# A change to a kernel

A Trainium2 kernel in raw Bass for eight cores. Each change is traced through the code before it is run; then its result is given, and at the end why.

## The inputs

From the reference program:

~~~python
D_MODEL = 2048
BATCH = 8
SEQ = 2048
DEPTH = 1
D_MIX = D_MODEL
ROPE_THETA = 10000.0
RMS_EPS = 1e-6
NEG_INF = -1e30
TINY = 1e-30
Q_BLOCK = 128
WIDTH_A = D_MIX // 2
HEAD_DIM_A = 128
N_HEADS_A = WIDTH_A // HEAD_DIM_A
N_KV_A = 2
GROUP_A = N_HEADS_A // N_KV_A
KV_A = N_KV_A * HEAD_DIM_A
CMP_BLOCK = 32
CMP_STRIDE = 16
CMP_HIDDEN = 256
SEL_BLOCK = 64
SEL_TOPK = 16
SEL_Q_CHUNK = 32
WIN_A = 512
FORCE_SCORE = 1e4
WIDTH_B = D_MIX - WIDTH_A
HEAD_DIM_B = 64
N_HEADS_B = WIDTH_B // HEAD_DIM_B
N_KV_B = 2
GROUP_B = N_HEADS_B // N_KV_B
KV_B = N_KV_B * HEAD_DIM_B
WIN_B = 128
IN_SIZES = (WIDTH_A, KV_A, KV_A, KV_A, KV_A, KV_A, KV_A, WIDTH_A, 3 * N_HEADS_A,
            WIDTH_B, KV_B, KV_B, WIDTH_B)
D_IN = 2 * WIDTH_A + 6 * KV_A + 3 * N_HEADS_A + 2 * WIDTH_B + 2 * KV_B
def setup_inputs(seed: int = 0) -> dict:
    key = jax.random.key(seed)
    ks = jax.random.split(key, 12)
    def nrm(k, shape, scale):
        return jax.random.normal(k, shape, jnp.float32) * scale
    flat_in = CMP_BLOCK * HEAD_DIM_A
    return {
        'x': nrm(ks[0], (BATCH, SEQ, D_MODEL), 1.0),
        'w_in': nrm(ks[1], (DEPTH, D_MODEL, D_IN), D_MODEL ** -0.5),
        'cmp_k_w1': nrm(ks[2], (DEPTH, flat_in, CMP_HIDDEN), flat_in ** -0.5),
        'cmp_k_w2': nrm(ks[3], (DEPTH, CMP_HIDDEN, HEAD_DIM_A), CMP_HIDDEN ** -0.5),
        'cmp_v_w1': nrm(ks[4], (DEPTH, flat_in, CMP_HIDDEN), flat_in ** -0.5),
        'cmp_v_w2': nrm(ks[5], (DEPTH, CMP_HIDDEN, HEAD_DIM_A), CMP_HIDDEN ** -0.5),
        'cmp_k_pos': nrm(ks[6], (DEPTH, CMP_BLOCK, HEAD_DIM_A), 0.1),
        'cmp_v_pos': nrm(ks[7], (DEPTH, CMP_BLOCK, HEAD_DIM_A), 0.1),
        'sinks': nrm(ks[8], (DEPTH, N_HEADS_B), 1.0),
        'w_out': nrm(ks[9], (DEPTH, D_MIX, D_MODEL), D_MIX ** -0.5),
        'norm_g': 1.0 + nrm(ks[10], (DEPTH, D_MODEL), 0.01),
        'final_g': 1.0 + nrm(ks[11], (D_MODEL,), 0.01),
    }
~~~

## The kernel

This version passes the check below. Parts that the changes do not touch are left out, as marked.

~~~python
import math
from contextlib import ExitStack
import numpy as np
import ml_dtypes
import concourse.bass as bass
import concourse.mybir as mybir
from concourse.bass_utils import run_bass_kernel_spmd
F32 = mybir.dt.float32
BF16 = mybir.dt.bfloat16
ALU = mybir.AluOpType
ACTF = mybir.ActivationFunctionType
S = 2048
D = 2048
NT = 16
NQG = 4
RMS_EPS = 1e-6
TINY = 1e-30
NEGBIG = -30000.0
def flat(ap3):
    return ap3.rearrange("p a b -> p (a b)")
def bc_mid(ap2d, n):
    a = ap2d.ap
    return bass.AP(ap2d.tensor, ap2d.offset, [list(a[0]), [0, n]] + [list(x) for x in a[1:]])
def bc_last(ap2d, n):
    a = ap2d.ap
    return bass.AP(ap2d.tensor, ap2d.offset, [list(x) for x in a] + [[0, n]])
def _consts():
    bf = ml_dtypes.bfloat16
    c = {}
    pos = np.arange(S, dtype=np.float32)
    def tab(d):
        inv = (np.float32(10000.0) ** (-(np.arange(0, d, 2, dtype=np.float32)) / np.float32(d))).astype(np.float32)
        ang = (pos[:, None] * inv[None, :]).astype(np.float32)
        return np.cos(ang).astype(np.float32), np.sin(ang).astype(np.float32)
    cA, sA = tab(128)
    cB, sB = tab(64)
    c["ropeA"] = np.ascontiguousarray(np.concatenate([cA, -sA, sA], axis=1).reshape(NT, 128, 192))
    c["ropeB"] = np.ascontiguousarray(np.concatenate([cB, -sB, sB], axis=1).reshape(NT, 128, 96))
    c["ident"] = np.eye(128, dtype=np.float32).astype(bf)
    cs = np.arange(127) * 16
    js = np.arange(32) * 64
    ov = ((cs[:, None] < js[None, :] + 64) & (cs[:, None] + 32 > js[None, :])).astype(np.float32)
    ovp = np.zeros((128, 32), np.float32)
    ovp[:127] = ov
    c["overlap"] = ovp.astype(bf)
    es = (np.arange(S)[None, :] // 64 == np.arange(32)[:, None]).astype(np.float32)
    esp = np.zeros((128, S), np.float32)
    esp[:32] = es
    c["esel"] = esp.astype(bf)
    t = np.arange(S)[:, None]
    j = np.arange(32)[None, :]
    cur = t // 64
    forced = (j == 0) | (j == cur) | (j == cur - 1)
    valid = (j * 64) <= t
    vmask = (valid & ~forced).astype(np.float32)
    cconst = np.where(forced, 1e4, np.where(valid, 0.0, -1.0)).astype(np.float32)
    sc = np.stack([vmask, cconst], axis=1)
    c["selc"] = np.ascontiguousarray(sc.reshape(NT, 128, 64))
    return c
def _tiled(w):
    return np.ascontiguousarray(w.reshape(16, 128, w.shape[1]).transpose(1, 0, 2))
def _weight_blocks(w_in):
    sizes = (1024, 256, 256, 256, 256, 256, 256, 1024, 24, 1024, 128, 128, 1024)
    offs = np.cumsum((0,) + sizes)
    names = ["qa", "kca", "vca", "ksa", "vsa", "kwa", "vwa", "za", "ga", "qb", "kb", "vb", "zb"]
    c = {n: w_in[:, offs[i]:offs[i + 1]] for i, n in enumerate(names)}
    cat = [
        [c["kca"], c["ksa"][:, :128], c["kwa"][:, :128]],
        [c["vca"], c["vsa"][:, :128], c["vwa"][:, :128]],
        [c["qa"][:, :512]],
        [c["ksa"][:, 128:], c["kwa"][:, 128:], c["vsa"][:, 128:], c["vwa"][:, 128:]],
        [c["qa"][:, 512:]],
        [c["qb"][:, :512]],
        [c["qb"][:, 512:]],
        [c["za"][:, :512]],
        [c["za"][:, 512:]],
        [c["zb"][:, :512]],
        [c["zb"][:, 512:]],
    ]
    big = np.stack([_tiled(np.concatenate(x, axis=1)) for x in cat])
    return big, _tiled(np.concatenate([c["kb"], c["vb"]], axis=1)), _tiled(c["ga"])
class Prog:
    pass
KC_KS_KW, VC_VS_VW, QA0, K1_V1, QA1, QB0, QB1, ZA0, ZA1, ZB0, ZB1, KB_VB, GATES = range(13)
WIDTH = [512] * 11 + [256, 24]
ROPED = (KC_KS_KW, QA0, K1_V1, QA1, QB0, QB1, KB_VB)
GATED = (ZA0, ZA1, ZB0, ZB1)
CHUNKS = {KC_KS_KW: 4, VC_VS_VW: 2, QA0: 4, K1_V1: 2, QA1: 4, QB0: 4, QB1: 4, ZA0: 4, ZA1: 4, ZB0: 4, ZB1: 4,
          KB_VB: 2, GATES: 0}
BANKS = (2, 0, 1)
LA = 4
NPX = 6
NKR = 4
NRT = 6
LB = 2
EARLY = (KC_KS_KW, VC_VS_VW)
N_EARLY = 2 * NT
class Blk:
    pass
class Unit:
    pass
class Step:
    pass
class Order:
    def __init__(self):
        self.items = []
        self.blocks = []
        self.c = dict(n=0, j=0, r=0, rd=0, ra=0, kd=0, ka=0)
        self.bank_of = {}
        self.turned_in = {}
        self.nbt_in = {}
        self.n_nbt = 0
        self.held = []
        self.rot = 0
    def add(self, *item):
        self.items.append(item)
    def block(self, bid, tt, bank):
        c = self.c
        b = Blk()
        b.bid, b.tt, b.bank, b.w = bid, tt, bank, WIDTH[bid]
        b.prev = self.bank_of.get(bank)
        b.kt0 = self.turned_in.get(bank, 0)
        b.nbt0 = self.nbt_in.get(bank, 0)
        self.bank_of[bank] = b
        b.n, b.j, b.r, b.kd0, b.rd0 = c["n"], c["j"], c["r"], c["kd"], c["rd"]
        c["n"] += 1
        if bid in ROPED:
            c["r"] += 1
            c["rd"] += 1
            c["kd"] += 2 if bid == KB_VB else 1
        if bid in GATED:
            c["rd"] += 1
            c["kd"] += 1
        if bid == VC_VS_VW:
            c["ka"] += 1
        if bid in (VC_VS_VW, GATES) or bid in GATED:
            c["ra"] += 1
        if CHUNKS[bid]:
            c["j"] += 1
        b.rd, b.ra, b.kd, b.ka = c["rd"], c["ra"], c["kd"], c["ka"]
        if bid in EARLY:
            b.tbank = 4 if b.j % 2 else 7
            b.tfree = max(0, b.j - 1)
            self.turned_in[b.tbank] = c["j"]
        self.blocks.append(b)
        return b
    def dense(self, bid, tt):
        b = self.block(bid, tt, BANKS[self.rot % 3])
        self.rot += 1
        self.add("mm", b, 0, 16)
        if bid in EARLY:
            self.held.append(b)
        elif bid != GATES:
            self.add("kt", b)
        if self.held and (bid not in EARLY or len(self.held) > 2):
            self.add("kt", self.held.pop(0))
Q_SEL = {2: 0, 3: 1}
def steps_a(u):
    Q = u.Q
    if u.br == 0:
        return [(0, 0, 512, "cmp")]
    out = []
    if u.br == 2:
        for r in range(-4, 4):
            kt = 4 * Q + r
            if kt >= 0:
                out.append((kt, 0, (r + 5) * 128, (r + 4, "atri")) if r < 0 else (kt, r * 128, 512, (r, "tri")))
    else:
        for kt in range(0, 4 * Q + 4):
            r = kt - 4 * Q
            out.append((kt, 0, 512, None) if r < 0 else (kt, r * 128, 512, (r, "tri")))
    return out
def plan_a():
    groups = [(k, Q) for k in range(2) for Q in range(NQG)]
    longs, inside = [], {}
    for n in range(len(groups)):
        for g, br in ((0, 2), (1, 2), (2, 2), (0, 1), (3, 2), (1, 1), (2, 1), (3, 1)):
            longs.append((n, g, br))
    for i, (n, g, br) in enumerate(longs):
        if br == 1 and n + 1 < len(groups):
            inside[i + 1] = (n + 1, g, 0)
    inside[0], inside[1] = (0, 2, 0), (0, 3, 0)
    units = []
    seq = []
    def unit(n, g, br, pair):
        u = Unit()
        u.k, u.Q = groups[n]
        u.g, u.br, u.pair = g, br, pair
        u.h = 4 * u.k + g
        u.steps = []
        u.sel = (u.k * 2 + Q_SEL[u.Q]) if (br == 0 and g == 3 and u.Q >= 2) else None
        units.append(u)
        sl = steps_a(u)
        for si, (kt, lo, hi, mk) in enumerate(sl):
            s = Step()
            s.u, s.kt, s.lo, s.hi, s.mk = u, kt, lo, hi, mk
            s.first, s.last = si == 0, si == len(sl) - 1
            u.steps.append(s)
        return u
    seq += unit(0, 0, 0, 0).steps + unit(0, 1, 0, 1).steps
    for i, (n, g, br) in enumerate(longs):
        st = unit(n, g, br, i % 2).steps
        if i in inside:
            m = len(st) // 2
            st = st[:m] + unit(*inside[i], (i + 1) % 2).steps + st[m:]
        seq += st
    return units, seq
def plan_b():
    units, steps = [], []
    for i in range(8):
        for H in range(8):
            u = Unit()
            u.i, u.H, u.kvb = i, H, i // 4
            u.pair = len(units) % 2
            s = Step()
            s.u, s.first, s.last, s.mk = u, True, True, "band"
            u.steps = [s]
            units.append(u)
            steps.append(s)
    return units, steps
AU, ASTEP = plan_a()
NA = len(ASTEP)
BU, BSTEP = plan_b()
NU = len(AU) + len(BU)
def number(steps):
    f = mp = fin = 0
    last_of_pair = {}
    for s in steps:
        s.f = f
        f += 1
        if s.mk is not None:
            mp += 1
        s.mp = mp
        u = s.u
        if s.first:
            u.before = last_of_pair.get(u.pair)
            last_of_pair[u.pair] = u
        if s.last:
            fin += 1
            u.fin = fin
number(ASTEP + BSTEP)
def merge(o, head, steps, segments, la):
    cur = None
    f0 = steps[0].f
# ... lines 245 to 248 left out
    def left_out(u):
        free = bank if cur is None else 9 - bank
        o.n_nbt += 1
        o.add("nbt", u, free, o.bank_of[free])
        o.nbt_in[free] = o.n_nbt
# ... lines 254 to 278 left out
    def flush():
        while cur is not None or seg["todo"]:
            piece(16)
    for i in range(len(steps) + la):
        if seg is not None and i > seg["last"]:
            flush()
            seg = None
        if seg is None and segs and i >= segs[0][0]:
            first, last, blocks, before = segs.pop(0)
            seg = dict(last=last, todo=list(blocks), before=before, done=0, credit=0.0,
                       rate=16.0 * (len(blocks) - (i == 0)) / (last - first + 1))
            if i == 0:
                piece(16)
# ... lines 292 to 295 left out
            found = i + 8
        if search is not None and i == found:
            o.add("topk", search)
            search = None
        if f0 + i in NBT_AT:
            bias = NBT_AT[f0 + i]
        if f0 + i in NBT_BY and bias is not None:
            piece(16 if cur is None else 16 - cur[1])
        if i < len(steps):
            o.add("s", steps[i])
        if seg is not None:
            seg["credit"] += seg["rate"]
        if i < la and head == "attn_b":
            piece(6)
        if i >= la:
            s = steps[i - la]
            if seg is not None and seg["credit"] >= 1:
                piece(min(6, int(seg["credit"]) + 2) if head == "attn_b" else min(4, int(seg["credit"])))
            o.add("v", s)
    if seg is not None:
        flush()
    o.rot = 1
NBT_AT, NBT_BY, TOPK_AT = {}, set(), {}
for _u in AU:
    if _u.sel is not None:
        _w = [v for v in AU if v.br == 1 and v.k == _u.k and v.Q == _u.Q and v.g == 0][0]
        NBT_AT[_w.steps[0].f - 7] = _u
        NBT_BY.add(_w.steps[0].f - 3)
        TOPK_AT[_u.steps[0].f + LA + 1] = _u
K1_STEP = [s for s in ASTEP if s.u.k == 1 and s.u.br != 0][0].f
def plan_order():
    o = Order()
    for nm in ("w0", "w1"):
        o.add("load", nm)
    o.add("xs", 0)
    o.add("xm", 0)
    o.add("prep", 0)
    o.add("xs", 1)
    o.add("xm", 1)
    o.add("prep", 1)
    o.add("xs", 2)
    for t in range(NT):
        if t + 2 < NT:
            o.add("xm", t + 2)
        o.dense(KC_KS_KW, t)
        if t + 3 < NT:
            o.add("xs", t + 3)
        if t == 5:
            for tt in range(6):
                o.dense(VC_VS_VW, tt)
        elif t > 5:
            o.dense(VC_VS_VW, t)
        if t == 6:
            o.add("load", "w2")
            o.add("load", "ga")
        if t + 2 < NT:
            o.add("prep", t + 2)
    o.add("load", "w1k")
    o.add("load", "w1v")
    for t in range(NT):
        o.dense(QA0, t)
        o.dense(GATES, t)
        if t == 10:
            o.add("hid", 0)
            o.add("load", "w3")
        if t == 11:
            o.add("hid", 1)
            o.add("load", "w4")
        if t == 13:
            o.add("cout", 0)
            o.add("cout", 1)
    merge(o, "attn_a", ASTEP, [(0, K1_STEP - 1, [(K1_V1, t) for t in range(NT)] + [(QA1, t) for t in range(NT)],
                      {17: [("load", "w_kbvb")]}),
                     (K1_STEP, NA + LA - 1, [(KB_VB, t) for t in range(NT)] + [(ZA0, t) for t in range(NT)],
                      {0: [("load", "w_za0")], 17: [("load", "w_qb0")]})], LA)
    o.add("load", "w_qb1")
    for t in range(NT):
        o.dense(QB0, t)
    o.add("load", "w_za1")
    h = len(BSTEP) // 2
    merge(o, "attn_b", BSTEP, [(0, h - 1, [(QB1, t) for t in range(NT)], {}),
                     (h, len(BSTEP) + LB - 1, [(ZA1, t) for t in range(NT)], {0: [("load", "w_zb0")]})], LB)
    o.add("load", "w_zb1")
    for t in range(NT):
        o.dense(ZB0, t)
    o.add("load", "wo3")
    for t in range(NT):
        o.dense(ZB1, t)
        if t in (4, 8, 12):
            o.add("load", "wo%d" % (t // 4 - 1))
    return o
ORDER = plan_order()
BLOCKS = ORDER.blocks
NB = len(BLOCKS)
BY_J = {b.j: b for b in BLOCKS if b.bid != GATES}
def wait_turned(e, p, b):
    for j in range(max(0, b.j - N_EARLY - 1), b.j - N_EARLY + 1):
        e.wait_ge(p.d_kt[j % 2], 16 * (j // 2 + 1))
def wait_kr_free(e, p, b):
    if b.j >= NKR + N_EARLY:
        wait_turned(e, p, BY_J[b.j - NKR])
    elif b.j >= NKR:
        e.wait_ge(p.pe_kt, b.j - NKR + 1)
def blk_of(bid, tt):
    return [b for b in BLOCKS if b.bid == bid and b.tt == tt][0]
R0, R1, QAW = "R0", "R1", "QAW"
SPACE = {KC_KS_KW: R0, VC_VS_VW: R1, QA0: QAW, K1_V1: R0, QA1: R1, KB_VB: R0, ZA0: R1, QB0: R0, QB1: R1, ZA1: R0,
         ZB0: R1, ZB1: R0}
LANDED = {KC_KS_KW: 1, VC_VS_VW: 1, QA0: 1, K1_V1: 3, QA1: 3, KB_VB: 4, ZA0: 4, QB0: 5, QB1: 5, ZA1: 6, ZB0: 6,
          ZB1: 7}
def alloc(nc, ctx):
    p = Prog()
    p.nc = nc
    def din(name, shape, dt=F32):
        return nc.dram_tensor(name, list(shape), dt, kind="ExternalInput").ap()
    p.x_d = din("x", [S, D])
    p.wb_d = din("w_big", [11, 128, 16, 512])
    p.wkb_d = din("w_kbvb", [128, 16, 256])
    p.wga_d = din("w_ga", [128, 16, 24])
    p.wo_d = din("w_out", [4, 128, 16, 512])
    p.cw1_d = din("cmp_w1", [2, 128, 32, 256])
    p.cw2_d = din("cmp_w2", [2, 128, 2, 128])
    p.pos_d = din("pos_t", [2, 128, 32])
    p.sinks_d = din("sinks_bc", [128, 16])
    p.gcol_d = din("g_col", [128, 16])
    p.fg_d = din("fg_bc", [128, 16, 128])
    p.ropeA_d = din("ropeA", [NT, 128, 192])
    p.ropeB_d = din("ropeB", [NT, 128, 96])
    p.ident_d = din("ident", [128, 128], BF16)
    p.overlap_d = din("overlap", [128, 32], BF16)
    p.esel_d = din("esel", [128, S], BF16)
    p.selc_d = din("selc", [NT, 128, 64])
    p.out_d = nc.dram_tensor("out", [S, D], F32, kind="ExternalOutput").ap()
    def sb(name, shape, dt):
        return ctx.enter_context(nc.sbuf_tensor(name, list(shape), dt))
    def sem(name):
        return ctx.enter_context(nc.semaphore(name))
    p.HT = sb("HT", [128, 16, S], BF16)
    p.WO = [p.HT[:, :, 512 * i:512 * (i + 1)] for i in range(3)]
    p.FG = p.HT[:, :, 1536:1792].bitcast(F32)
    p.QYA = sb("QYA", [128, 8, S], BF16)
    lo = flat(p.QYA[:, 0:4, :])
    p.HB = [lo[:, 0:2048], lo[:, 2048:4096]]
    p.QAW = flat(p.QYA[:, 4:8, :]).rearrange("p (k c) -> p k c", k=16)
    KV = [sb(f"KV{k}", [128, 8224], BF16) for k in range(2)]
    p.KA = [KV[k][:, 0:4096].rearrange("p (b t) -> p b t", b=2) for k in range(2)]
    p.VS = [KV[k][:, 4096:6160].rearrange("p (t d) -> p t d", t=NT) for k in range(2)]
    p.VW = [KV[k][:, 6160:8224].rearrange("p (t d) -> p t d", t=NT) for k in range(2)]
    p.KB = KV[0][:, 0:4096].rearrange("p (k t) -> p k t", k=2)
    p.QB = [KV[1][:, 0:8192].rearrange("p (c t) -> p c t", c=4)]
    xs_in = KV[1][:, 0:8192].bitcast(F32)
    p.XIN = [xs_in[:, 0:2048], xs_in[:, 2048:4096], lo[:, 4096:8192].bitcast(F32)]
    p.R0 = sb("R0", [128, 8192], BF16)
    p.R1 = sb("R1", [128, 8192], BF16)
    xo0 = KV[0][:, 0:8192].bitcast(F32)
    xo1 = p.R0[:].bitcast(F32)
    p.XO = [xo0[:, 0:2048], xo0[:, 2048:4096], xo1[:, 0:2048], xo1[:, 2048:4096]]
    p.WO.append(p.R1[:].rearrange("p (k c) -> p k c", k=16))
    p.VB = sb("VB", [128, NT, 2, 65], BF16)
    U = sb("U", [128, 8320], BF16)
    p.CX = [U[:, 4160 * i:4160 * (i + 1)].rearrange("p (h m c) -> p h m c", h=2, m=16) for i in range(2)]
    p.ACC = [U[:, g * 1024:(g + 1) * 1024].bitcast(F32).rearrange("p (t d) -> p t d", t=4) for g in range(4)]
    p.ESEL = U[:, 5120:7168]
    p.SELB = U[:, 7168:8192].rearrange("p (s t) -> p s t", s=2)
    p.QB.append(U[:, 0:8192].rearrange("p (c t) -> p c t", c=4))
    px = sb("px", [128, NPX * 512], BF16)
    p.PX = [px[:, i * 512:(i + 1) * 512] for i in range(NPX)]
    p.PXB = [px[:, i * 1024:(i + 1) * 1024] for i in range(3)]
    p.JUNK = px[:, 0:2048]
    p.HID = px[:, 0:1016].rearrange("p (v j h c) -> p v j h c", v=2, j=2, h=2)
    kr = sb("kr", [128, NKR * 512], BF16)
    p.KR = [kr[:, i * 512:(i + 1) * 512] for i in range(NKR)]
    p.TA = sb("ta", [128, 512], F32)[:]
    p.TB = sb("tb", [128, 512], F32)[:]
    p.RT = [sb(f"rt{i}", [128, 192], F32) for i in range(NRT)]
    p.IDENT = sb("ident_s", [128, 128], BF16)
    p.GAW = sb("gaw", [128, 16, 24], BF16)
    p.GATES = sb("gates", [128, NT, 24], F32)
    p.KCT = sb("kct", [128, 2, 128], BF16)
    p.VCX = sb("vcx", [128, 2, 168], BF16)
    p.W2 = sb("w2", [128, 2, 2, 128], BF16)
    p.POS = sb("pos", [128, 2, 32], F32)
    p.GCOL = sb("gcol", [128, 16], F32)
    p.BIAS = sb("bias", [128, 4], F32)
    p.RSTD = sb("rstd", [128, NT], F32)
    p.SS = sb("ss", [128, NT], F32)
    p.SS2 = sb("ss2", [128, NT], F32)
    p.SSQ = sb("ssq", [128, 4], F32)
    p.RS2 = sb("rs2", [128, NT], F32)
    p.EPS_T = sb("eps_t", [128, 1], F32)
    p.ESINK = sb("esink", [128, 16], F32)
    p.SELCQ = sb("selcq", [128, 4, 64], F32)
    p.PSEL = sb("psel", [128, 4, 32], F32)
    p.SCO = sb("sco", [128, 4, 32], F32)
    p.SC2 = U[:, 4096:4352].bitcast(F32).rearrange("p (t j) -> p t j", t=4)
    p.RGATES = U[:, 4352:5120].bitcast(F32).rearrange("p (t c) -> p t c", t=NT)
    p.M8 = U[:, 8192:8256].bitcast(F32).rearrange("p (t j) -> p t j", t=4)
    p.M8b = U[:, 8256:8320].bitcast(F32).rearrange("p (t j) -> p t j", t=4)
    p.NB = sb("nb", [128, 4, 32], BF16)
    p.RD = sb("rd", [128, 8], F32)
    p.RD2 = sb("rd2", [128, 8], F32)
    p.GW = sb("gw", [128, 4], F32)
    p.TMPS = sb("tmps", [128, 4, 32], F32)
    p.SPACE = {R0: p.R0[:], R1: p.R1[:], QAW: flat(p.QAW)}
    p.SC = [ctx.enter_context(nc.psum_tensor(f"sc{i}", [128, 1024], F32)) for i in range(1)]
    b2 = ctx.enter_context(nc.psum_tensor("bk2", [128, 512], F32))
    p.PVT = [ctx.enter_context(nc.psum_tensor(f"pvt{i}", [128, 1024], F32)) for i in range(2)]
    b7 = ctx.enter_context(nc.psum_tensor("bk7", [128, 512], F32))
    p.BK = [p.SC[0][:, 0:512], p.SC[0][:, 512:1024], b2[:], p.PVT[0][:, 0:512], p.PVT[0][:, 512:1024],
            p.PVT[1][:, 0:512], p.PVT[1][:, 512:1024], b7[:]]
    p.BKb = [b.bitcast(BF16) for b in p.BK]
    p.PVBANK = [(3, 4), (5, 6)]
    p.SCB = [p.SC[0][:], p.PVT[0][:]]
    p.d_x = [sem(f"d_x{i}") for i in range(3)]
    p.d_xo = [sem(f"d_xo{i}") for i in range(4)]
    p.d_rt = [sem(f"d_rt{i}") for i in range(NRT)]
    p.d_c1, p.d_c2, p.d_ov, p.d_fg, p.d_selc = sem("d_c1"), sem("d_c2"), sem("d_ov"), sem("d_fg"), sem("d_selc")
    p.d_esel = sem("d_esel")
    p.d_w = {R0: sem("d_wr0"), R1: sem("d_wr1"), QAW: sem("d_wqa")}
    p.d_kt = [sem("d_kt0"), sem("d_kt1")]
    p.d_ga, p.d_w2 = sem("d_ga"), sem("d_w2")
    p.d_wo = [sem(f"d_wo{i}") for i in range(3)]
    p.d_out = [sem(f"d_out{i}") for i in range(4)]
    p.pe_tr, p.pe_pm, p.pe_kt, p.pe_hid, p.pe_cout = sem("pe_tr"), sem("pe_pm"), sem("pe_kt"), sem("pe_hid"), sem("pe_cout")
    p.pe_s, p.pe_pv, p.pe_nbt, p.pe_o = sem("pe_s"), sem("pe_pv"), sem("pe_nbt"), sem("pe_o")
    p.act_sq, p.act_ss, p.act_hb = sem("act_sq"), sem("act_ss"), sem("act_hb")
    p.act_pm, p.act_kr, p.act_kt, p.act_hid, p.act_cmp = (sem("act_pm"), sem("act_kr"), sem("act_kt"), sem("act_hid"),
                                                        sem("act_cmp"))
    p.act_p, p.act_selb, p.act_sink, p.act_s2 = sem("act_p"), sem("act_selb"), sem("act_sink"), sem("act_s2")
    p.dve_init, p.dve_rstd, p.dve_ht, p.dve_bias = sem("dve_init"), sem("dve_rstd"), sem("dve_ht"), sem("dve_bias")
    p.dve_pm, p.dve_kr, p.dve_gate = sem("dve_pm"), sem("dve_kr"), sem("dve_gate")
    p.dve_fin, p.dve_pvfree, p.dve_selc, p.dve_nb = sem("dve_fin"), sem("dve_pvfree"), sem("dve_selc"), sem("dve_nb")
    p.dve_add, p.dve_y, p.dve_rs2 = sem("dve_add"), sem("dve_y"), sem("dve_rs2")
    p.act_sq4, p.dve_s4 = sem("act_sq4"), sem("dve_s4")
    p.pool_m, p.pool_pos, p.pool_one, p.pool_selb = sem("pool_m"), sem("pool_pos"), sem("pool_one"), sem("pool_selb")
    return p
def sync_program(p):
    e = p.nc.sync
    xv = p.x_d.rearrange("(t p) d -> t p d", p=128)
    ov = p.out_d.rearrange("(t p) d -> t p d", p=128)
    roped = [b for b in BLOCKS if b.bid in ROPED]
    def rope_table(r):
        b = roped[r]
        if r >= NRT:
            e.wait_ge(p.dve_pm, roped[r - NRT].rd)
        if b.bid in (QB0, QB1, KB_VB):
            e.dma_start(out=p.RT[r % NRT][:, 0:96], in_=p.ropeB_d[b.tt]).then_inc(p.d_rt[r % NRT], 16)
        else:
            e.dma_start(out=p.RT[r % NRT][:], in_=p.ropeA_d[b.tt]).then_inc(p.d_rt[r % NRT], 16)
    def turned(b):
        ts_ = slice(b.tt * 128, (b.tt + 1) * 128)
        j = b.j - N_EARLY
        if b.bid == K1_V1:
            dst = p.KA[1][:, :, ts_]
        elif b.bid == KB_VB:
            dst = p.KB[:, :, ts_]
        elif b.bid in (QA0, ZA0):
            dst = p.QYA[:, 0:4, ts_]
        elif b.bid in (QA1, ZA1):
            dst = p.QYA[:, 4:8, ts_]
        else:
            dst = p.QB[0 if b.bid in (QB0, ZB0) else 1][:, :, ts_]
        e.wait_ge(p.dve_kr, b.kd)
        if j >= 2:
            e.wait_ge(p.d_kt[j % 2], 16 * (j // 2))
        e.dma_start(out=dst, in_=p.KR[b.j % NKR][:, 0:128 * CHUNKS[b.bid]], transpose=True).then_inc(p.d_kt[j % 2], 16)
    e.dma_start(out=p.IDENT[:], in_=p.ident_d).then_inc(p.d_c1, 16)
    e.dma_start(out=p.GCOL[:], in_=p.gcol_d).then_inc(p.d_c1, 16)
    e.dma_start(out=p.XIN[0], in_=xv[0]).then_inc(p.d_x[0], 16)
    e.dma_start(out=p.XIN[1], in_=xv[1]).then_inc(p.d_x[1], 16)
    e.wait_ge(p.d_x[1], 16)
    rope_table(0)
    e.wait_ge(p.d_w[R0], 32)
    e.dma_start(out=p.XIN[2], in_=xv[2]).then_inc(p.d_x[2], 16)
    for r in range(1, NRT):
        rope_table(r)
    ns = 0
    for it in ORDER.items:
        if it[0] == "xm":
            t = it[1] + 3
            if t < NT:
                e.wait_ge(p.act_hb, t - 2)
                e.dma_start(out=p.XIN[t % 3], in_=xv[t]).then_inc(p.d_x[t % 3], 16)
            if t == 9:
                e.dma_start(out=p.ESINK[:], in_=p.sinks_d).then_inc(p.d_c2, 16)
                for v in range(2):
                    e.dma_start(out=p.POS[:, v, :], in_=p.pos_d[v]).then_inc(p.d_c2, 16)
                e.wait_ge(p.dve_init, 8)
                for k in range(2):
                    e.dma_start(out=p.VCX[:, k, 129:161], in_=p.overlap_d).then_inc(p.d_ov, 16)
        elif it[0] == "kt":
            b = it[1]
            if b.bid not in EARLY:
                turned(b)
            if b.bid in ROPED and b.r + NRT < len(roped):
                rope_table(b.r + NRT)
        elif it[0] == "attn_a":
            e.wait_ge(p.pe_hid, 4)
            e.dma_start(out=p.ESEL, in_=p.esel_d).then_inc(p.d_esel, 16)
        elif it[0] == "s":
            s = it[1]
            u = s.u
            if s.f < NA and u.br == 0 and u.g == 0 and u.Q >= 2:
                if ns:
                    e.wait_ge(p.dve_selc, ns)
                e.dma_start(out=p.SELCQ[:], in_=p.selc_d[4 * u.Q:4 * u.Q + 4].rearrange("t p c -> p t c")
                            ).then_inc(p.d_selc, 16)
                ns += 1
    for tt in range(NT):
        if tt == 0:
            e.wait_ge(p.pe_pv, NA + len(BSTEP))
        if tt == 2:
            e.wait_ge(p.pe_pm, NB)
        if tt >= 4:
            e.wait_ge(p.d_out[tt % 4], 16 * (tt // 4))
        e.dma_start(out=p.XO[tt % 4], in_=xv[tt]).then_inc(p.d_xo[tt % 4], 16)
        if tt == 3:
            e.dma_start(out=p.FG, in_=p.fg_d).then_inc(p.d_fg, 16)
        if tt >= 3:
            e.wait_ge(p.dve_y, tt - 2)
            e.dma_start(out=ov[tt - 3], in_=p.XO[(tt - 3) % 4]).then_inc(p.d_out[(tt - 3) % 4], 16)
    for tt in range(NT - 3, NT - 1):
        e.wait_ge(p.dve_y, tt + 1)
        e.dma_start(out=ov[tt], in_=p.XO[tt % 4]).then_inc(p.d_out[tt % 4], 16)
    for i in range(4):
        c = slice(512 * i, 512 * i + 512)
        e.wait_ge(p.dve_y, NT + i)
        e.dma_start(out=ov[NT - 1][:, c], in_=p.XO[(NT - 1) % 4][:, c]).then_inc(p.d_out[(NT - 1) % 4], 16)
    for i in range(4):
        e.wait_ge(p.d_out[i], 16 * (NT // 4 + (3 if i == (NT - 1) % 4 else 0)))
def pool_program(p):
    e = p.nc.gpsimd
    LOADS = {"w0": KC_KS_KW, "w1": VC_VS_VW, "w2": QA0, "w3": K1_V1, "w4": QA1, "w_za0": ZA0, "w_qb0": QB0,
             "w_qb1": QB1, "w_za1": ZA1, "w_zb0": ZB0, "w_zb1": ZB1}
    def slab(dst, src, sem):
        for kc in range(0, 16, 8):
            e.dma_start(out=dst[:, kc:kc + 8, :], in_=src[:, kc:kc + 8, :]).then_inc(sem, 16)
    def space(bid):
        w = WIDTH[bid]
        return p.SPACE[SPACE[bid]][:, 0:16 * w].rearrange("p (k c) -> p k c", k=16)
    def load(nm):
        if nm == "ga":
            e.dma_start(out=p.GAW[:], in_=p.wga_d).then_inc(p.d_ga, 16)
            for v in range(2):
                e.dma_start(out=p.W2[:, v, :, :], in_=p.cw2_d[v]).then_inc(p.d_w2, 16)
        elif nm in ("w1k", "w1v"):
            v = ("w1k", "w1v").index(nm)
            e.wait_ge(p.pe_pm, blk_of((KC_KS_KW, VC_VS_VW)[v], NT - 1).n + 1)
            dst = (p.R0, p.R1)[v][:].rearrange("p (l j) -> p l j", l=32)
            for l0 in (0, 16):
                e.dma_start(out=dst[:, l0:l0 + 16, :], in_=p.cw1_d[v][:, l0:l0 + 16, :]
                            ).then_inc(p.d_w[(R0, R1)[v]], 16)
        elif nm == "w_kbvb":
            e.wait_ge(p.pe_pm, blk_of(K1_V1, NT - 1).n + 1)
            slab(space(KB_VB), p.wkb_d, p.d_w[R0])
        elif nm in ("wo0", "wo1", "wo2"):
            i = int(nm[2])
            e.wait_ge(p.pe_pm, blk_of(ZB1, 4 * i + 3).n + 1)
            slab(p.WO[i], p.wo_d[i], p.d_wo[i])
        elif nm == "wo3":
            e.wait_ge(p.pe_pm, blk_of(ZB0, NT - 1).n + 1)
            slab(p.WO[3], p.wo_d[3], p.d_w[R1])
        else:
            bid = LOADS[nm]
            if nm in ("w3", "w4"):
                e.wait_ge(p.pe_hid, 2 if nm == "w3" else 4)
            elif nm == "w2":
                e.wait_ge(p.pe_pm, blk_of(KC_KS_KW, 6).n + 1)
            elif nm == "w0":
                e.wait_ge(p.d_x[0], 16)
            elif nm == "w1":
                e.wait_ge(p.d_x[1], 32)
            else:
                before = {ZA0: QA1, QB0: KB_VB, QB1: ZA0, ZA1: QB0, ZB0: QB1, ZB1: ZA1}[bid]
                e.wait_ge(p.pe_pm, blk_of(before, NT - 1).n + 1)
            slab(space(bid), p.wb_d[bid], p.d_w[SPACE[bid]])
    m = 0
    for it in ORDER.items:
        if it[0] == "load":
            load(it[1])
            if it[1] == "ga":
                e.wait_ge(p.d_c2, 48)
                for v in range(2):
                    for h in range(2):
                        e.tensor_copy(out=p.CX[v][:, h, :, 128:130],
                                      in_=p.POS[:, v, :].rearrange("p (a m) -> p m a", a=2)).then_inc(p.pool_pos, 1)
        elif it[0] == "attn_a":
            e.wait_ge(p.act_hb, NT)
# ... lines 684 to 716 left out
def w_of(p, bid):
    if bid == GATES:
        return p.GAW[:], p.d_ga, 16
    w = WIDTH[bid]
    return (p.SPACE[SPACE[bid]][:, 0:16 * w].rearrange("p (k c) -> p k c", k=16), p.d_w[SPACE[bid]], 32 * LANDED[bid])
def pe_program(p):
    e = p.nc.tensor
    e.wait_ge(p.d_c1, 32)
    def prep(t):
        e.wait_ge(p.act_hb, t + 1)
        for half in range(2):
            if t >= 1:
                e.wait_ge(p.dve_ht, 2 * t - 1 + half)
            for kc in range(half * 8, half * 8 + 8):
                i = e.transpose(out=p.BKb[5 + half][:, (kc % 8) * 128:(kc % 8 + 1) * 128],
                                in_=p.HB[t % 2][:, kc * 128:(kc + 1) * 128], identity=p.IDENT[:])
            i.then_inc(p.pe_tr, 1)
# ... lines 734 to 751 left out
    def turn(b):
        e.wait_ge(p.dve_kr, b.kd)
        e.wait_ge(p.act_kr, b.ka)
        e.wait_ge(p.act_kt, b.tfree)
        for c in range(CHUNKS[b.bid]):
            i = e.transpose(out=p.BKb[b.tbank][:, c * 128:(c + 1) * 128], in_=p.KR[b.j % NKR][:, c * 128:(c + 1) * 128],
                            identity=p.IDENT[:])
        i.then_inc(p.pe_kt, 1)
# ... lines 760 to 772 left out
    def compressed(v):
        e.wait_ge(p.d_w2, 32)
        e.wait_ge(p.act_hid, 2 * v + 2)
        if v == 0:
            out = p.BK[3][:, 0:254].rearrange("p (h c) -> p h c", h=2)
            for jc in range(2):
                i = e.matmul(out, lhsT=p.W2[:, 0, jc, :], rhs=p.HID[:, 0, jc, :, :], start=(jc == 0), stop=(jc == 1))
        else:
            for h in range(2):
                for jc in range(2):
                    i = e.matmul(p.BK[5][0:127, h * 128:(h + 1) * 128], lhsT=p.HID[:, 1, jc, h, :],
                                 rhs=p.W2[:, 1, jc, :], start=(jc == 0), stop=(jc == 1))
        i.then_inc(p.pe_cout, 1)
    def scores_a(s):
        u = s.u
# ... lines 788 to 791 left out
        if s.f >= 2:
            e.wait_ge(p.act_p, s.f - 1)
        if u.br == 0:
            i = e.matmul(bank[0:127, 0:512], lhsT=p.KCT[:, u.k, 0:127], rhs=qs, start=True, stop=True)
        else:
            b0 = s.lo + 128 if s.kt >= 4 * u.Q else s.lo
            biased = u.br == 1 and u.Q >= 2 and b0 < s.hi
            if biased and s.first:
                e.wait_ge(p.d_esel, 16)
                e.wait_ge(p.act_selb, 2 * u.k + Q_SEL[u.Q] + 1)
            i = e.matmul(bank[:, s.lo:s.hi], lhsT=p.KA[u.k][:, u.br - 1, s.kt * 128:(s.kt + 1) * 128], rhs=qs,
                         start=True, stop=not biased, skip_group_check=True)
            if biased:
# ... lines 805 to 807 left out
    def values_a(s):
# ... lines 809 to 813 left out
        if s.first:
            u.clear = [True, True]
            if u.before is not None:
                e.wait_ge(p.dve_pvfree, u.before.fin)
            if u.br != 0 and u.k == 0:
                e.wait_ge(p.act_pm, blk_of(VC_VS_VW, NT - 1).ra)
            elif u.br != 0:
                e.wait_ge(p.dve_pm, blk_of(K1_V1, NT - 1).rd)
        rows = 127 if u.br == 0 else 128
        vv = (p.VCX[0:127, u.k, 0:161], p.VS[u.k][:, s.kt, :], p.VW[u.k][:, s.kt, :])[u.br]
        for c in range(s.lo // 128, s.hi // 128):
            half = c // 2
# ... lines 826 to 831 left out
    def left_out(u, bank, last):
        e.wait_ge(p.dve_nb, 4 * u.sel + 4)
        e.wait_ge(p.dve_pm, last.rd)
        e.wait_ge(p.act_pm, last.ra)
        for c in range(4):
            i = e.transpose(out=p.BKb[bank][0:32, c * 128:(c + 1) * 128], in_=p.NB[:, c, :], identity=p.IDENT[:])
        i.then_inc(p.pe_nbt, 1)
    def scores_b(s):
# ... lines 840 to 870 left out
    def output(m):
        tt, blk = m // 4, (3, 0, 1, 2)[m % 4]
        if m == 0:
            e.wait_ge(p.dve_pvfree, NU)
            wait_turned(e, p, blk_of(ZA1, NT - 1))
        if blk == 3:
            wait_turned(e, p, blk_of(ZB1, tt))
# ... lines 878 to 889 left out
    for it in ORDER.items:
# ... lines 891 to 906 left out
        elif kind == "attn_b":
            e.wait_ge(p.dve_pm, max(it[1][0].rd, it[1][1].rd))
            e.wait_ge(p.act_pm, max(it[1][0].ra, it[1][1].ra))
            e.wait_ge(p.dve_pvfree, len(AU))
        elif kind == "s":
            if it[1].f < NA:
# ... lines 913 to 924 left out
def act_program(p):
# ... lines 926 to 928 left out
    def squares(t):
        e.wait_ge(p.d_x[t % 3], 16 * (t // 3 + 1))
        e.wait_ge(p.act_sq, t)
        e.activation(out=p.JUNK, in_=p.XIN[t % 3], func=ACTF.Square, accum_out=p.SS[:, t:t + 1]).then_inc(p.act_sq, 1)
        e.wait_ge(p.act_sq, t + 1)
        e.activation(out=p.SS[:, t:t + 1], in_=p.SS[:, t:t + 1], func=ACTF.Sqrt, scale=1.0 / D,
                     bias=p.EPS_T[:, 0:1]).then_inc(p.act_ss, 1)
    def normalise(t):
        e.wait_ge(p.dve_rstd, t + 1)
        if t >= 2:
            e.wait_ge(p.pe_tr, 2 * t - 2)
        e.mul(out=p.HB[t % 2], in_=p.XIN[t % 3], mul=p.RSTD[:, t:t + 1]).then_inc(p.act_hb, 1)
    def post(b):
        pm = p.BK[b.bank]
        if b.bid == VC_VS_VW:
            e.wait_ge(p.pe_pm, b.n + 1)
            if b.j >= NKR:
                e.wait_ge(p.pe_kt, b.j - NKR + 1)
            e.copy(out=p.KR[b.j % NKR][:, 0:256], in_=pm[:, 0:256]).then_inc(p.act_kr, 1)
            e.copy(out=p.VS[0][:, b.tt, 0:128], in_=pm[:, 256:384])
            e.copy(out=p.VW[0][:, b.tt, 0:128], in_=pm[:, 384:512]).then_inc(p.act_pm, 1)
# ... lines 950 to 956 left out
    def turned(b):
        ts_ = slice(b.tt * 128, (b.tt + 1) * 128)
        src = p.BKb[b.tbank]
        e.wait_ge(p.pe_kt, b.j + 1)
        v = 0 if b.bid == KC_KS_KW else 1
        i = e.copy(out=p.CX[v][:, :, :, b.tt * 8:b.tt * 8 + 8],
                   in_=src[:, 0:256].rearrange("p (h c m) -> p h m c", h=2, c=8))
        if v == 0:
            i = e.copy(out=p.KA[0][:, :, ts_], in_=src[:, 256:512].rearrange("p (c t) -> p c t", c=2))
        i.then_inc(p.act_kt, 1)
    for it in ORDER.items:
# ... lines 968 to 986 left out
        elif kind == "cout":
            e.wait_ge(p.pe_cout, it[1] + 1)
            if it[1] == 0:
                e.copy(out=p.KCT[:, :, 0:127], in_=p.BK[3][:, 0:254].rearrange("p (h c) -> p h c", h=2)
# ... lines 991 to 994 left out
        elif kind == "s":
            s = it[1]
            e.wait_ge(p.pe_s, s.f + 1)
            if s.f < NPX:
                e.wait_ge(p.pe_cout, 2)
            elif s.f < NA:
                e.wait_ge(p.pe_pv, s.f - NPX + 1)
            else:
                e.wait_ge(p.pe_pv, max(NA, s.f - 2))
            if s.f < NA:
                rows = 127 if s.u.br == 0 else 128
                e.activation(out=p.PX[s.f % NPX][0:rows, s.lo:s.hi], in_=p.BK[s.f % 2][0:rows, s.lo:s.hi],
                             func=ACTF.Exp, scale=1.0 / math.sqrt(128.0)).then_inc(p.act_p, 1)
# ... lines 1008 to 1037 left out
def dve_program(p):
# ... lines 1039 to 1075 left out
    def post(b):
        nonlocal n_kr
        if b.bid in ROPED:
            kr = p.KR[b.j % NKR]
            e.wait_ge(p.pe_pm, b.n + 1)
            e.wait_ge(p.d_rt[b.r % NRT], 16 * (b.r // NRT + 1))
# ... lines 1082 to 1095 left out
        elif b.bid in GATED:
            ts_ = slice(b.tt * 128, (b.tt + 1) * 128)
            o = {ZA0: p.QYA[:, 0:4, ts_], ZA1: p.QYA[:, 4:8, ts_], ZB0: p.QB[0][:, :, ts_], ZB1: p.QB[1][:, :, ts_]}[b.bid]
            e.wait_ge(p.act_pm, b.ra)
            e.scalar_tensor_tensor(out=p.TB, in0=p.TA, scalar=1.0, in1=p.BK[b.bank][:, 0:512], op0=ALU.add,
# ... lines 1101 to 1104 left out
            wait_kr_free(e, p, b)
            e.scalar_tensor_tensor(out=p.KR[b.j % NKR].rearrange("p (c d) -> p c d", c=4),
                                   in0=p.TB.rearrange("p (c d) -> p c d", c=4), scalar=0.5, in1=o, op0=ALU.mult,
                                   op1=ALU.mult).then_inc(p.dve_kr, 1)
            n_kr += 1
    def finish_a(u):
        nonlocal nf, ns
        pv4 = p.PVT[u.pair][:].rearrange("p (t c) -> p t c", t=4)
        psel = u.br == 0 and u.Q >= 2
        at = (slice(4 * u.Q, 4 * u.Q + 4), u.h * 3 + u.br)
        e.wait_ge(p.pe_pv, u.steps[-1].f + 1)
        e.wait_ge(p.dve_fin, nf)
# ... lines 1117 to 1131 left out
        e.wait_ge(p.dve_fin, nf)
        if u.br == 0:
            i = e.tensor_tensor(out=p.ACC[u.g], in0=pv4[:, :, 0:128], in1=bc_last(p.GW[:], 128), op=ALU.mult)
            if not psel:
# ... lines 1136 to 1147 left out
        else:
            if u.br == 1:
                o = p.QYA[:, u.h, u.Q * 512:(u.Q + 1) * 512].rearrange("p (t d) -> p t d", t=4)
            else:
# ... lines 1152 to 1157 left out
        if u.sel is not None:
            ns += 1
            e.wait_ge(p.d_selc, 16 * ns)
            e.wait_ge(p.dve_fin, nf)
            e.tensor_tensor(out=p.SCO[:], in0=p.PSEL[:], in1=p.SELCQ[:, :, 0:32], op=ALU.mult).then_inc(p.dve_fin, 1)
            e.wait_ge(p.dve_fin, nf + 1)
            e.tensor_tensor(out=p.SCO[:], in0=p.SCO[:], in1=p.SELCQ[:, :, 32:64], op=ALU.add).then_inc(p.dve_selc, 1)
            e.wait_ge(p.dve_selc, ns)
            nf += 1
    def search(u):
# ... lines 1168 to 1180 left out
        for i in range(4):
            e.wait_ge(p.dve_fin, nf + 9 + i)
            e.tensor_scalar(out=p.NB[:, i, :], in0=p.SCO[:, i, :], scalar1=p.M8b[:, i, 7:8], scalar2=NEGBIG,
                            op0=ALU.is_lt, op1=ALU.mult).then_inc(p.dve_nb, 1)
        nf += 12
# ... lines 1186 to 1200 left out
    for it in ORDER.items:
        kind = it[0]
        if kind == "xs":
            t = it[1]
            e.wait_ge(p.act_ss, t + 1)
            e.reciprocal(out=p.RSTD[:, t:t + 1], in_=p.SS[:, t:t + 1]).then_inc(p.dve_rstd, 1)
        elif kind == "prep":
            t = it[1]
# ... lines 1209 to 1243 left out
    for tt in range(NT):
# ... lines 1245 to 1255 left out
        e.wait_ge(p.act_s2, 2 * tt + (1 if tt == NT - 1 else 2))
        e.reciprocal(out=p.RS2[:, tt:tt + 1], in_=p.SS2[:, tt:tt + 1]).then_inc(p.dve_rs2, 1)
        e.wait_ge(p.dve_rs2, tt + 1)
        if tt == 0:
            e.wait_ge(p.d_fg, 16)
        xs3 = xs.rearrange("p (k c) -> p k c", k=16)
        if tt == NT - 1:
            for i in range(4):
                c = slice(4 * i, 4 * i + 4)
                e.scalar_tensor_tensor(out=xs3[:, c, :], in0=xs3[:, c, :], scalar=p.RS2[:, tt:tt + 1], in1=p.FG[:, c, :],
                                       op0=ALU.mult, op1=ALU.mult).then_inc(p.dve_y, 1)
            break
        e.scalar_tensor_tensor(out=xs3, in0=xs3, scalar=p.RS2[:, tt:tt + 1], in1=p.FG, op0=ALU.mult, op1=ALU.mult
                               ).then_inc(p.dve_y, 1)
def build():
    nc = bass.Bass("TRN2", target_bir_lowering=False)
    ctx = ExitStack()
    p = alloc(nc, ctx)
    sync_program(p)
    pool_program(p)
    pe_program(p)
    act_program(p)
    dve_program(p)
    return nc, ctx
def make_in_maps(x, w_in, cmp_k_w1, cmp_k_w2, cmp_v_w1, cmp_v_w2, cmp_k_pos, cmp_v_pos,
# ... lines 1281 to 1284 left out
    def w1(w):
        return np.asarray(w[0], np.float32).reshape(32, 128, 256).transpose(1, 0, 2)
    def w2(w):
        return np.asarray(w[0], np.float32).reshape(2, 128, 128).transpose(1, 0, 2)
    shared = {
        "w_big": big, "w_kbvb": wkb, "w_ga": wga,
        "w_out": np.stack([_tiled(wo[:, 512 * i:512 * (i + 1)]) for i in range(4)]),
        "cmp_w1": np.ascontiguousarray(np.stack([w1(cmp_k_w1), w1(cmp_v_w1)])),
# ... lines 1293 to 1306 left out
def kernel(**inputs):
    inputs = {k: np.asarray(v) for k, v in inputs.items()}
    in_maps = make_in_maps(**inputs)
    nc, ctx = build()
    with ctx:
        res = run_bass_kernel_spmd(nc, in_maps, core_ids=list(range(8)))
    outs = [np.asarray(r["out"], np.float32) for r in res.results]
    return np.stack(outs, axis=0)
~~~

## The check

Each version is built for the chip and then run in the instruction-level simulator with its race detector on. The run must end, and the outputs must be finite and agree with the reference within bounds. A version can fail by a data race, a semaphore race, a deadlock, NaN or inf, wrong values, a read of memory that it has not written, or a refusal by the build. The simulator fills memory that was never written with NaN and refuses most reads of bytes that still belong to an earlier tile.

## Change 1, to the kernel above

~~~diff
--- before.py
+++ after.py
@@ -90,7 +90,7 @@
 BANKS = (2, 0, 1)
 LA = 4
 NPX = 6
-NKR = 4
+NKR = 5
 NRT = 6
 LB = 2
 EARLY = (KC_KS_KW, VC_VS_VW)
@@ -360,12 +360,11 @@
             o.add("load", "w3")
         if t == 11:
             o.add("hid", 1)
-            o.add("load", "w4")
         if t == 13:
             o.add("cout", 0)
             o.add("cout", 1)
     merge(o, "attn_a", ASTEP, [(0, K1_STEP - 1, [(K1_V1, t) for t in range(NT)] + [(QA1, t) for t in range(NT)],
-                      {17: [("load", "w_kbvb")]}),
+                      {4: [("load", "w4")], 17: [("load", "w_kbvb")]}),
                      (K1_STEP, NA + LA - 1, [(KB_VB, t) for t in range(NT)] + [(ZA0, t) for t in range(NT)],
                       {0: [("load", "w_za0")], 17: [("load", "w_qb0")]})], LA)
     o.add("load", "w_qb1")
@@ -374,7 +373,7 @@
     o.add("load", "w_za1")
     h = len(BSTEP) // 2
     merge(o, "attn_b", BSTEP, [(0, h - 1, [(QB1, t) for t in range(NT)], {}),
-                     (h, len(BSTEP) + LB - 1, [(ZA1, t) for t in range(NT)], {0: [("load", "w_zb0")]})], LB)
+                     (h, len(BSTEP) + LB - 1, [(ZA1, t) for t in range(NT)], {4: [("load", "w_zb0")]})], LB)
     o.add("load", "w_zb1")
     for t in range(NT):
         o.dense(ZB0, t)
~~~

### Trace

1. Hunks, in order.
 - `NKR = 4` becomes 5. This touches the tensor `kr` (`[128, NKR * 512]` BF16), the slot index `b.j % NKR`, `wait_kr_free`, and the ACT wait on `pe_kt`.
 - The `w4` load (QA1's weights into R1, `d_w[R1]`) leaves t == 11 and becomes key 4 of the first attn_a segment.
 - The `w_zb0` load (ZB0's weights into R1) moves from key 0 to key 4 of the second attn_b segment.

2. Ring reuse, early blocks. Could slot j % 5 be overwritten before it is turned? Writers wait `e.wait_ge(p.pe_kt, b.j - NKR + 1)`. For j=5 that is pe_kt >= 1, so block 0 is turned. For j=31 it is 27, so block 26 is turned. Turns leave `held` by `pop(0)`, so they follow j. When the other engine wrote the slot before, `turn` had already waited `dve_kr` and `act_kr`, which orders the two writes. Closed.

3. Ring reuse, later blocks. For j=32..36 the `elif` asks for pe_kt 28..32, and 32 early turns exist. For j=37, `BY_J[32]` makes `wait_turned` cover transpose 0: d_kt[0] >= 16. For j=38 it covers transposes 0 and 1, both parities. An odd ring length might confuse the two semaphores, but `turned` issues j only after `e.wait_ge(p.d_kt[j % 2], 16 * (j // 2))`, so one transpose per semaphore is in flight. No count can be met by a different transfer.

4. Moved `w4`. It still waits `pe_hid` >= 4, so the reads of cmp_w1 in R1 are done. R1's loads remain w1, w1v, w4: 32, 64, 96. `LANDED[QA1] = 3` gives 96. QA1 starts at block 16 of the segment and the load is keyed at 4. The code in `piece` that consumes `before` is left out, but keys 0 and 17 are used in the same dictionary form. Could Pool reach the load too late? It waits only on `pe_hid`, which the earlier `hid` items supply, so this wait adds no cycle.

5. Moved `w_zb0`. It waits for `pe_pm` past the last QB1 block, so R1's reader is finished. R1's sequence stays za0 (4), qb1 (5), zb0 (6), and `LANDED[ZB0]` is 6. ZB0 follows attn_b in the order, so the load precedes its use. Closed.

6. Space. `kr` grows from 4096 to 5120 bytes per partition. Does it still fit? Every `sb` tensor, in bytes per partition:
 - HT 65536, QYA 32768, KV 2 × 16448 = 32896, R0 and R1 32768: 163968.
 - VB 4160, U 16640, px 6144, kr 5120: 196032.
 - ta and tb 4096, six rt at 768 = 4608: 204736.
 - ident 256, gaw 768, gates 1536, kct 512, vcx 672, w2 1024, pos 256: 209760.
 - gcol 64, bias 16, rstd/ss/ss2 192, ssq 16, rs2 64, eps 4, esink 64: 210180.
 - selcq 1024, psel 512, sco 512, nb 256, rd and rd2 64, gw 16, tmps 512: 213076.

7. The limit. The Trainium skill, on its SBUF page, gives 224 KiB active per partition less 16 KiB of DMA-descriptor scratch, about 208 KiB usable. That is 229376 − 16384 = 212992. The new total of 213076 exceeds it by 84 bytes. The old total was 212052, which fits with 940 bytes to spare, so the passing version agrees with this limit. Any padding of the small tensors could only add.

8. Could something in the total be shared rather than additive? Each `sb` call enters its tensor in the common `ctx`, which is held until after the run, so none is freed. The aliases (`HB`, `XIN`, `ACC`, `ESEL`, `SC2`, `M8`) are slices of tensors counted once. Nothing in the diff shrinks another tensor, so the excess stands.

9. Weighing. The two load moves and the ring arithmetic close by `pe_hid`, `pe_pm`, `pe_kt` and `d_kt`. The 84-byte excess is met in `alloc`, before any instruction is made, and on every schedule. The page's "about" leaves slight doubt over the exact limit. The forecast is a refusal for lack of SBUF space.

Verdict before the run: the build refuses it (chance of passing: 10 in 100).

### Result

The version was refused by the build.

~~~text
AssertionError: ran out of SBUF while allocating tensor tmps (dt.float32[128, 4, 32]); need 512B, have 208B (base=229136, top=229344)
  line 1309, in kernel: nc, ctx = build()
  line 1272, in build: p = alloc(nc, ctx)
  line 497, in alloc: p.TMPS = sb("tmps", [128, 4, 32], F32)
  line 429, in sb: return ctx.enter_context(nc.sbuf_tensor(name, list(shape), dt))
~~~

## Trying a fix

Steps 6 and 7 of the trace found this fault: `NKR = 5` makes `kr` 1024 bytes larger. The message meets it at `tmps`, the last `sb` tensor, which needs 512B where 229344 − 229136 leaves 208B, so 304 bytes are missing. A repair must free them. `SELCQ` fits the 1024 bytes of `W2`, dead after `compressed`.

~~~diff
--- before.py
+++ after.py
@@ -484,5 +484,5 @@
     p.EPS_T = sb("eps_t", [128, 1], F32)
     p.ESINK = sb("esink", [128, 16], F32)
-    p.SELCQ = sb("selcq", [128, 4, 64], F32)
+    p.SELCQ = p.W2[:].rearrange("p v j d -> p (v j d)").bitcast(F32).rearrange("p (t c) -> p t c", t=4)
     p.PSEL = sb("psel", [128, 4, 32], F32)
     p.SCO = sb("sco", [128, 4, 32], F32)
@@ -598,5 +598,5 @@
                 if ns:
                     e.wait_ge(p.dve_selc, ns)
-                e.dma_start(out=p.SELCQ[:], in_=p.selc_d[4 * u.Q:4 * u.Q + 4].rearrange("t p c -> p t c")
+                e.dma_start(out=p.SELCQ, in_=p.selc_d[4 * u.Q:4 * u.Q + 4].rearrange("t p c -> p t c")
                             ).then_inc(p.d_selc, 16)
                 ns += 1
~~~

Sharing frees 1024 bytes, exactly what `kr` gained, so the total returns to the passing one. The new risk is a race on `W2`. Before the first `SELCQ` transfer, the sync queue's `turned` waits on `dve_kr` for QA0 block 14, whose `pe_pm` follows both `cout` matmuls on the tensor queue. Those waited for `d_w2`, which orders the old load too. A left-out use of either name and the moved loads in `piece` remain small doubts. Chance of passing: 88 in 100.

The patched version passed the check.

The run confirms that the space now suffices and that `SELCQ` over `W2` passes the race detector; the patched version was not run on a chip. The patch cures the shortage, adds no wait and keeps the whole change. `W2` cannot be used again once the first `SELCQ` transfer starts. That nothing else reads `W2` rests partly on left-out lines, and no run tested the ring or either load move alone.

## Why change 1 failed

All tensors made by `sb` stay in `ctx` together, so their sizes, the reserved DMA-descriptor scratch and the allocator's own overhead must fit below the top that the message gives; the Trainium skill's SBUF page gives only an approximate limit. Before the change, the smaller ring left about 700 bytes free after the last tensor, less than the 1024 that a fifth slot takes.

On a chip. The build refuses this version, so no program exists and nothing reaches a chip.

The trace in hindsight. The forecast was right, and step 6 decided it: its tensor sums recount correctly. Step 7's "exceeds it by 84 bytes" is false, since the message gives 512 − 208 = 304, and its margin "940 bytes to spare" was about 700. The first is off by 220 bytes. Of these, 32 are shown, since the top stands 32 below 229376; the other 188, with the scratch taken as exactly 16 KiB, are space that the plain sum does not count, and the message does not break them down. Step 9 repeats "84-byte". Step 4 rested partly on the left-out `piece`. Both load moves and the ring of five stay in the patched version, which settles those doubts under the check.

To carry over. When a ring constant such as `NKR` grows in a kernel that nearly fills SBUF, add up all tensors allocated together in bytes per partition against the limit that remains after the scratch, and allow for a few hundred bytes of allocator overhead beyond the plain sum.
